# A change to a kernel

A Trainium2 kernel in raw Bass. Each change is traced through the code before it is run; then its result is given, and at the end why.

## The inputs

From the reference program:

~~~python
D_MODEL = 1024
BATCH = 1
SEQ = 512
DEPTH = 2
MLA_HEADS = 8
MLA_Q_LORA = 256
MLA_KV_LORA = 128
MLA_NOPE = 64
MLA_ROPE = 32
MLA_V = 64
MLA_WIDTH = MLA_HEADS * MLA_V
DIFF_HEADS = 4
DIFF_HEAD_DIM = 64
DIFF_WIDTH = DIFF_HEADS * 2 * DIFF_HEAD_DIM
DIFF_ROT = DIFF_HEAD_DIM // 4
ROPE_THETA = 500000.0
Q_BLOCK = 128
DEEPNORM_ALPHA = (2 * DEPTH) ** 0.25
DEEPNORM_BETA = (8 * DEPTH) ** -0.25
LN_EPS = 1e-5
RMS_EPS = 1e-6
IN_SPLITS = (MLA_Q_LORA, MLA_KV_LORA, MLA_ROPE, MLA_WIDTH,
             DIFF_WIDTH, DIFF_WIDTH, DIFF_WIDTH, DIFF_WIDTH, 2 * D_MODEL)
IN_COLS = sum(IN_SPLITS)
SSM_WIDTH = 512
SSM_GROUP = 16
SSM_GROUPS = SSM_WIDTH // SSM_GROUP
SSM_STATE = 64
LOG_DT_MIN = math.log(1e-3)
LOG_DT_MAX = math.log(1e-1)
ATTN_HEADS = 8
HEAD_DIM = 64
ATTN_WIDTH = ATTN_HEADS * HEAD_DIM
D_FF = 2816
FFN_RES = 0.5
N_SUB = 3
IN_WIDTH = SSM_WIDTH + 3 * ATTN_WIDTH + ATTN_HEADS + 2 * D_MODEL
_drawn_inputs = setup_inputs
def setup_inputs(seed=0):
    out = dict(first_inputs(seed))
    for name, value in second_inputs(seed + 1).items():
        if name != "x":
            out[name + "_2"] = value
    return out
def setup_inputs(seed=0):
    import zlib
    import numpy as np
    out = dict(_drawn_inputs(seed))
    spreads = {}
    factors = {'g_q': 8.0,
     'w_q_up': 3.417,
     'g_kv': 8.0,
     'w_kv_up': 3.075,
     'diff_lambda': 2.829,
     'g_diff': 8.0,
     'w_branch_a': 3.06,
     'b_merge': 8.0,
     'mod_b_2': 2.9,
     'norm_pre_2': 4.306,
     'norm_post_2': 5.621,
     'ssm_a_re_2': 200.0,
     'ssm_a_im_2': 65.64,
     'ssm_log_dt_2': 80.832,
     'ssm_b_re_2': 118.52,
     'ssm_b_im_2': 114.736,
     'ssm_c_re_2': 126.632,
     'ssm_c_im_2': 125.856}
    for name, (base, spread) in spreads.items():
        noise = np.random.default_rng([zlib.crc32(name.encode()), seed]).standard_normal(out[name].shape)
        drawn = base * np.exp(spread * noise) if base else spread * noise
        out[name] = __import__('jax').numpy.asarray(drawn.astype(out[name].dtype))
    for name, factor in factors.items():
        out[name] = (out[name] * factor).astype(out[name].dtype)
    return out
~~~

## The kernel

This version passes the check below. Parts that the changes do not touch are left out, as marked.

~~~python
import math
import numpy as np
import concourse.bass as bass
from concourse import mybir
from contextlib import ExitStack
F32 = mybir.dt.float32
F32R = mybir.dt.float32r
ALU = mybir.AluOpType
ACT = mybir.ActivationFunctionType
AX = mybir.AxisListType
P = 128
D = 1024
T = 512
DEPTH = 2
KT = D // P
# ... lines 16 to 35 left out
SW, SG, SN, SP_ = 512, 16, 16, 64
# ... lines 37 to 43 left out
NSUB = 3
MODC = NSUB * 3 * D
CH = 8
# ... lines 47 to 79 left out
class Ring:
    def __init__(self, raw, hi, lo):
        self.raw, self.hi, self.lo = raw, hi, lo
    def signals(self, sem):
        own = Ring(self.raw, self.hi, self.lo)
        own.load = [sem(f"w_load{s}") for s in range(RING)]
        own.hi_done, own.lo_done, own.used = sem("w_hi_done"), sem("w_lo_done"), sem("w_used")
        return own
class Signals:
    def __init__(self, nc, ctx, ring, tag):
        self.nc, self.ctx, self.tag, self.sems = nc, ctx, tag, []
        self.ring = ring.signals(self.sem)
        self.evac = [self.sem(f"evacuated{b}") for b in range(8)]
# ... lines 93 to 120 left out
def values(nc, pe, ring, b0, xh, xl, out, after=None):
# ... lines 122 to 153 left out
def first_block(nc, block, mem, consts, own, prev, after, bank, xT, xh, xl, l, w_in, g_q, w_q_up, g_kv, w_kv_up,
# ... lines 155 to 157 left out
    ring, evac, s_x, sem = own.ring, own.evac, own.x_ready, own.sem
# ... lines 159 to 177 left out
    SG = mem("SG", [P, 2 * TT, T], F32)
# ... lines 179 to 233 left out
    B_OUT = B_BB + NG1 + 1 + 4 * (KT - NG1 - 1)
    B_END = B_OUT + KT
# ... lines 236 to 268 left out
    before = [max((d for d in range(i) if slot_of[d] is not None and slot_of[d] == slot_of[i]), default=-1) for i in range(NCH)]
    load_at, at = [], 0
    for i in range(NCH):
# ... lines 272 to 276 left out
        load_at.append(min(at, B_END))
# ... lines 278 to 286 left out
    used, turn = [0] * 8, {}
    def hold(label, b):
        turn[label] = (b, used[b])
        used[b] += 1
    if prev is None:
# ... lines 292 to 335 left out
    turns = {n: [g for g in range(NGR) if turned_after[g] == n] for n in range(B_VD, B_END)}
# ... lines 337 to 362 left out
    own.used, own.end, own.spreads, own.s_spread = used, B_END, 2 + HD, s_spread
# ... lines 364 to 366 left out
    def free(pe, label):
        b, k = turn[label]
        if k:
            pe.wait_ge(evac[b], k)
        elif prev is not None:
            pe.wait_ge(prev.evac[b], prev.used[b])
        return bank[b]
    def held(label):
        return bank[turn[label][0]]
    def read(ins, label):
        return ins.then_inc(evac[turn[label][0]], 1)
    def wait_read(eng, label):
        b, k = turn[label]
        eng.wait_ge(evac[b], k + 1)
# ... lines 381 to 389 left out
    def _(sp):
# ... lines 391 to 404 left out
        def modulation(i):
# ... lines 406 to 408 left out
            elif i < 3:
                sp.wait_ge(s_cn, 3)
                sp.wait_ge(s_sums, 1)
            elif i < FIRST_CH:
                sp.wait_ge(ring.used, B_VD)
            elif slot < 7:
# ... lines 415 to 429 left out
        if prev is None:
# ... lines 431 to 434 left out
        for n in range(B_END):
            if n < RING and prev is not None:
                sp.wait_ge(prev.ring.lo_done, prev.end + n - (RING - 1))
            if n == B_QD:
                if prev is not None:
                    sp.wait_ge(prev.s_spread, prev.spreads)
# ... lines 441 to 447 left out
            if n == 2 * RING:
                if prev is not None:
                    sp.wait_ge(prev.ring.used, prev.end)
# ... lines 451 to 458 left out
        for i in range(NCH):
            if load_at[i] == B_END:
                modulation(i)
    @block.gpsimd
    def _(pool):
        if prev is None:
# ... lines 465 to 468 left out
        for n in range(B_END):
            if n < RING and prev is not None:
                pool.wait_ge(prev.ring.used, prev.end + n - (RING - 1))
            split_lo(nc, pool, ring, n, n % 4, width(n))
    @block.tensor
    def _(pe):
# ... lines 475 to 485 left out
        if prev is None:
# ... lines 487 to 702 left out
        def tile_sums(m):
            total, square = ((free(pe, x) if m == 0 else held(x)) for x in ("mean", "square"))
            deviated(pe, m)
            last = packed_sums(nc, total, xT[:, m, :], ones[:, 2, 0:32], m == 0, m == KT - 1)
# ... lines 707 to 711 left out
        for m in range(4, KT):
# ... lines 713 to 715 left out
            for k in range(KT):
                if m == 4 and k == 2:
                    nc.tensor.matmul(free(pe, "near"), ones[:, 1, :], xT[:, 0, :], start=True, stop=True).then_inc(s_stat, 1)
# ... lines 719 to 729 left out
    def _(act):
        def hi(n):
            if n < B_END:
# ... lines 733 to 735 left out
        if prev is None:
# ... lines 737 to 854 left out
        def hi_next(n):
            if after is not None:
                act.wait_ge(ring.used, B_END + n - (RING - 1))
                split_hi(nc, act, after.ring, n, 0, n, BLK)
        for m in range(KT):
# ... lines 860 to 866 left out
            nc.scalar.activation(lnq[m % 4][:, :], xT[:, m, :], ACT.Square).then_inc(s_act, 1)
        wait_read(act, "square")
        nc.scalar.activation(lstd[:, :], lvar[:, :], ACT.Sqrt, bias=eps[:, 2:3]).then_inc(s_std, 1)
        for m in range(KT):
            act.wait_ge(s_norm, m + 1)
            nc.scalar.activation(xT[:, m, :], xT[:, m, :], ACT.Identity, bias=vcol[:, V_LB + m:V_LB + m + 1]).then_inc(s_final, 1)
            if after is not None:
                act.wait_ge(s_final, m + 1)
                nc.scalar.activation(xh[:, m, :], xT[:, m, :], ACT.Copy).then_inc(s_high, 1)
# ... lines 876 to 878 left out
    def _(dve):
        step = Count(s_dve)
        V = nc.vector
        if prev is None:
            for i in range(KT):
                dve.wait_ge(s_xhi, i + 1)
                V.tensor_tensor(xl[:, i, :], held(("in", i)), xh[:, i, :].bitcast(F32), ALU.subtract).then_inc(s_x, 1)
                read(V.tensor_copy(xT[:, i, :], held(("in", i))), ("in", i))
# ... lines 887 to 894 left out
        V.tensor_reduce(lsum[:, :], lprod[:, :, :], AX.X, ALU.add).then_inc(s_lsum, 1)
# ... lines 896 to 898 left out
        def small_root(n, x, label, e):
# ... lines 900 to 904 left out
            read(V.scalar_tensor_tensor(y, held(label)[:, 0:k], e, y, ALU.add, ALU.mult), label)
            wait_read(dve, label)
            step.done(dve, V.tensor_scalar(y, y, -0.5, 1.5, ALU.mult, ALU.add))
# ... lines 908 to 910 left out
        step.done(dve, V.scalar_tensor_tensor(cs[:, :], cs[:, :], 1.0, vcol[:, V_C:V_C + KT], ALU.add, ALU.mult))
# ... lines 912 to 915 left out
        def rotate(x, label, r, cos, sin):
# ... lines 917 to 919 left out
            return V.tensor_tensor(x, x, tmp[r, :], ALU.add)
# ... lines 921 to 946 left out
        def chunk(i):
# ... lines 948 to 950 left out
            for k in range(2):
# ... lines 952 to 955 left out
                else:
                    ins = V.scalar_tensor_tensor(macc[:, :], w, cc, macc[:, :], ALU.mult, ALU.add)
# ... lines 958 to 969 left out
        def half_chunk(h):
# ... lines 971 to 977 left out
            else:
                dve.wait_ge(s_hused, h)
                ins = V.scalar_tensor_tensor(macc_c[:, :], w, cc, macc_c[:, :], ALU.mult, ALU.add)
            ins.then_inc(s_hused, 1)
        def gated(i):
            label = ("ga", i) if i < 4 else ("gb", i - 4)
            dve.wait_ge(s_th, i + 1)
            read(V.scalar_tensor_tensor(SG[:, i, :], SG[:, i, :], 1.0, held(label)[:, :], ALU.add, ALU.mult), label)
# ... lines 986 to 1017 left out
        def probs_d(j):
# ... lines 1019 to 1024 left out
            V.scalar_tensor_tensor(a[:, :], b[:, :], rinv[:, 1, 2 * j + 1:2 * j + 2], a[:, :], ALU.mult, ALU.add).then_inc(s_p, 1)
# ... lines 1026 to 1033 left out
        def taken(n):
# ... lines 1035 to 1037 left out
            if kind == "ba":
# ... lines 1039 to 1041 left out
                read(V.scalar_tensor_tensor(G1[m][:, :], G1[m][:, :], 1.0, held(label)[:, :], ALU.add, ALU.mult), label)
                wait_read(dve, label)
            if kind == "bb":
# ... lines 1045 to 1048 left out
                read(V.scalar_tensor_tensor(b[:, :], b[:, :], 1.0, held(label)[:, :], ALU.add, ALU.mult), label)
                wait_read(dve, label)
                step.done(dve, V.tensor_tensor(a[:, :], a[:, :], b[:, :], ALU.add))
# ... lines 1052 to 1090 left out
        def residual(m):
            dve.wait_ge(ring.used, B_OUT + m + 1)
            label = ("out", m)
            if m < 4:
                read(V.scalar_tensor_tensor(xT[:, m, :], xT[:, m, :], ALPHA, held(label)[:, :], ALU.mult, ALU.add), label)
            else:
                read(V.tensor_tensor(xT[:, m, :], xT[:, m, :], held(label)[:, :], ALU.add), label)
# ... lines 1098 to 1103 left out
        for m in range(4):
            residual(m)
# ... lines 1106 to 1114 left out
        for m in range(4):
            wait_read(dve, ("out", m))
            V.tensor_tensor(xT[:, m, :], xT[:, m, :], near, ALU.subtract).then_inc(s_dev, 1)
        for m in range(4, KT):
            ins = V.scalar_tensor_tensor(xT[:, m, :], xT[:, m, :], ALPHA, near, ALU.mult, ALU.subtract)
# ... lines 1120 to 1125 left out
        for m in range(4, KT):
            residual(m)
            if m == 6:
                mod_columns(NGR - 2)
            if m < 6:
                late_chunks(B_OUT + m + 1)
        mod_columns(NGR - 1)
        dve.wait_ge(s_stat, 2)
        read(V.tensor_copy(lmean[:, :], held("mean")[:, 0:P]), "mean")
        wait_read(dve, "mean")
        step.done(dve, V.tensor_tensor(lvar[:, :], lmean[:, :], lmean[:, :], ALU.mult))
        dve.wait_ge(s_stat, 3)
        read(V.tensor_tensor(lvar[:, :], held("square")[:, 0:P], lvar[:, :], ALU.subtract), "square")
        wait_read(dve, "square")
        dve.wait_ge(s_std, 2 + HD)
        step.done(dve, V.reciprocal(lstd[:, :], lstd[:, :]))
        step.done(dve, V.tensor_tensor(lnew[:, :], lstd[:, :], lstd[:, :], ALU.mult))
        step.done(dve, V.scalar_tensor_tensor(lnew[:, :], lvar[:, :], LN_EPS, lnew[:, :], ALU.add, ALU.mult))
        step.done(dve, V.tensor_scalar(lnew[:, :], lnew[:, :], -0.5, 1.5, ALU.mult, ALU.add))
        V.tensor_tensor(lstd[:, :], lstd[:, :], lnew[:, :], ALU.mult).then_inc(s_root, 1)
        dve.wait_ge(s_root, 2 + HD)
        V.scalar_tensor_tensor(lmean[:, :], lmean[:, :], -1.0, lstd[:, :], ALU.mult, ALU.mult).then_inc(s_root, 1)
        def normalise(m):
            x, g = xT[:, m, :], vcol[:, V_LG + m:V_LG + m + 1]
            ins = V.scalar_tensor_tensor(x, x, g, held("rstd")[:, :], ALU.mult, ALU.mult)
            if m == KT - 1:
                read(ins, "rstd")
                wait_read(dve, "rstd")
            else:
                step.done(dve, ins)
            if m == 0:
                dve.wait_ge(s_spread, 4 + HD)
            V.scalar_tensor_tensor(x, held("moved")[:, :], g, x, ALU.mult, ALU.add).then_inc(s_norm, 1)
        def low_next(m):
            if after is not None:
                dve.wait_ge(s_high, m + 1)
                V.tensor_tensor(xl[:, m, :], xT[:, m, :], xh[:, m, :].bitcast(F32), ALU.subtract).then_inc(after.x_ready, 1)
        dve.wait_ge(s_spread, 3 + HD)
        for m in range(KT):
            normalise(m)
            if m:
                low_next(m - 1)
        dve.wait_ge(s_norm, KT)
        low_next(KT - 1)
        read(V.memset(lnew[:, 0:1], 0.0), "moved")
LN2 = math.log(2.0)
LN2_HI = float(np.float32(0.693359375))
LN2_LO = LN2 - LN2_HI
TWO_PI = 2 * math.pi
PI2_A = 6.28125
PI2_B = 0.0019350051879882812
PI2_C = TWO_PI - PI2_A - PI2_B
ROUND = 12582912.0
PI_IN = 3.1415925
SECOND_SIGNALS = (
# ... lines 1181 to 1187 stand in the diff
    chunk_out=4, y_turned=4, gelu_square=4, gelu_arg=4, gelu_tanh=4, skip_added=4, z_split=4, f_split=1,
    f_logits=1, f_biased=1, f_exp=1, f_log=1, cum_ready=1, scores=HF * TT, maxima=HF * TT, probs=HF * TT,
    turned=HF * TT, attended=HF, o_high=HF // 2, merged=KT)
class SecondSignals(Signals):
    def __init__(self, nc, ctx, ring, tag, layer, mixer):
        Signals.__init__(self, nc, ctx, ring, tag)
# ... lines 1194 to 1200 stand in the diff
    ident, mask, ones, eps, u_dram, g_dram = consts
    ring, evac, s, since = own.ring, own.evac, own.s, own.since
    EXITS = 2 if after is None else NSUB
    E0 = 0 if prev is None else 1
    GP = NG // 2
    V_MB, V_NP, V_NQ, V_FB, NV = 0, 72, 96, 120, 121
    vrow = mem("vrow2", [P, P], F32)
    vcol = mem("vcol2", [P, P], F32)
    H2 = 32 + HF
    fb, modc, pre_s, ms, posts = carried
    post_s, post_next = (posts[i % 2] for i in (l, l + 1))
    prow = mem("prow", [P, P], F32)
    pcol = mem("pcol", [P, 3, GP], F32)
    ldt = mem("ldt", [P, 2], F32)
    Br, Bi = mem("Br", [P, GP, SG], F32), mem("Bi", [P, GP, SG], F32)
    fw = mem("fw", [P, KT, HF], F32)
    macc = [mem(f"th{i}", [P, T], F32) for i in range(2)]
    sqt = [mem(f"sqt{i}", [P, T], F32) for i in range(2)]
    acc, roots = mem("acc2", [P, T], F32), mem("rstd", [P, 4, P], F32)
    warm = mem("warm", [P, 1], F32)
    post_r, pre_r = roots[:, 0, :], roots[:, 1, :]
    ms_t = mem("ms_t", [P, P], F32, over="tables_sb", skip=8 * P)
    th = macc
    PX = macc + sqt
    dmat = mem("dmat", [P, CH, SG], F32, over="ones")
    Bbr, Bbi = mem("Bbr", [P, GP + 1, SG], F32), mem("Bbi", [P, GP + 1, SG], F32)
    ident_r, mask_r = mem("ident_r", [P, P], F32R, over="vrow2"), mem("mask_r", [P, P], F32R, over="prow")
    pick = mem("pick", [P, HF], F32R)
    mem.align()
    big = mem.at
    HH = mem("HH", [P, FT, T], F32R)
    HL = mem("HL", [P, FT, T], F32R)
    rows_out = mem("rows_out", [P, TT, D], F32, over="HH")
    y = mem("y", [P, KT, T], F32, over="xh")
    ysq = [mem(f"ysq{i}", [P, T], F32, over="xl", skip=4 * T * i) for i in range(2)]
    ycr = [mem(f"ycr{i}", [P, T], F32, over="xl", skip=4 * T * (2 + i)) for i in range(2)]
    tot = {x: mem(f"tot_{x}", [P, T], F32, over="xl", skip=4 * T * (4 + i)) for i, x in enumerate(("sq", "ysq", "ycr"))}
    mem.at = big
    QT = mem("QT2", [P, HF // 2, T], F32)
    KTr = mem("KT2", [P, HF // 2, T], F32)
    VT = mem("VT", [P, TT, SW], F32)
    Cr, Ci = mem("Cr", [P, GP, 9, SG], F32), mem("Ci", [P, GP, 9, SG], F32)
    Kn = mem("Kn", [P, CH, P], F32)
    Btr, Bti = mem("Btr", [P, GP, P], F32), mem("Bti", [P, GP, P], F32)
    Mt = mem("Mt", [P, NG, P], F32)
    us = mem("us", [P, 4, CH, NC], F32)
    PWr, PWi = mem("PWr", [P, CH, GP], F32), mem("PWi", [P, CH, GP], F32)
    places = dict(w1=0, w2=1, re=2, ex=3, co=4, s1=5, a=6, b=7, fr=8, fi=9, tx=10, dt=11, em1=11, kf=12, y=12, m2=12,
                  r=13, x=13, cm1=13, k=14, n=14, sh=14, ki=15, yr=15)
    def home(x):
        i = places[x]
        return dict(over="vcol2", skip=64 * i) if i < 8 else dict(over="ones", skip=64 * i)
# ... lines 1253 to 1285 left out
    used, turn = [0] * 8, {}
    def hold(label, b):
        turn[label] = (b, used[b])
        used[b] += 1
    def hold_loop(label, banks, times):
        turn[label] = {b: used[b] for b in banks}
        for b in banks:
            used[b] += times
    if prev is None:
# ... lines 1295 to 1306 left out
            hold((q, t), t)
    hold("f", 4)
    for t in range(4):
        hold(("v", t), t)
    NF = 2 * KT
    NFA = 10
    parts = [(f, range(a, b)) for i in range(0, NF - NFA, 3) for f, cuts in
             zip(range(NFA + i, NFA + i + 3), ((0, 3, 6, 8), (0, 3, 6, 8), (0, 4, 8))) for a, b in zip(cuts, cuts[1:])]
    hold(("g", 0), 0)
    hold(("g", 1), 1)
    for i in range(2):
        hold(("kt", i), 2 + i)
    for i in range(8):
        hold(("bt", i), 4 + i % 4)
    for i in range(2):
        hold(("xr", i), 4 + i)
        hold(("xi", i), 6 + i)
    for f in range(2, NFA):
        hold(("g", f), f % 4 if f < NFA - 2 else f - NFA + 8)
    NI = HF * TT
    NS = NI // 2
    YS = 2
    for f in range(NFA, NF):
        hold(("g", f), 7)
    for j in range(2 * YS + 16):
        hold(("t", j), 4)
    for i in range(4):
        hold(("y", i), 5)
    for i in range(4):
        hold(("yt", i), 5)
    for j in range(NI):
        hold(("s", j), j % 4)
        if j >= 2 * YS + 16:
            hold(("t", j), 4 + j % 2)
    for p in range(HF // 2):
        hold(("o", p), 6)
    for m in range(KT):
        for i, x in enumerate(("zv", "zg", "ab")):
            hold((x, m), 3 * (m % 2) + i)
    for m in range(KT):
        hold(("mo", m), m % 4)
    for label, b in (("sq1", 7), ("ysq1", 6), ("ycr1", 5), ("post1", 4), ("pre2", 7)):
        hold(label, b)
    hold_loop("in1", range(4), FT // 2)
    hold_loop("out1", range(2), KT // 2)
    if after is None:
        hold("sq2", 7)
        hold("post2", 4)
        for k, b in enumerate((0, 1, 2, 3, 5, 6, 7, 0)):
            hold(("out", k), b)
    else:
        hold("vec_next", 5)
# ... lines 1359 to 1364 stand in the diff
    def kept(f):
        return s[f"gate_out{staged[f]}"], 16 * (staged[0:f + 1].count(staged[f]))
    def place(j):
        p, q = divmod(j // 2, TT)
        return p, q, j % 2, 2 * p + j % 2
    def free(pe, label):
        b, k = turn[label]
        if k:
            pe.wait_ge(evac[b], k)
        elif prev is not None:
            pe.wait_ge(prev.evac[b], prev.bank_used[b])
        return bank[b]
    def held(label):
        return bank[turn[label][0]]
    def read(ins, label):
        return ins.then_inc(evac[turn[label][0]], 1)
    def wait_read(eng, label):
        b, k = turn[label]
        eng.wait_ge(evac[b], k + 1)
    def stage(i):
        return (s, i) if i < NSUB else (after.s, 0)
    def taken(i, m):
        if i == 1:
            b, k = turn[("mo", m)]
            return evac[b], k + 1
        return evac[m % 2], turn[f"out{i // 2}"][m % 2] + m // 2 + 1
    B_IN = (0, 44 + 32 + 16 + 32 + 8)
    B_OF = (B_IN[0] + 44, B_IN[1] + 44)
    B_U = B_OF[0] + 32
    B_K, B_Q, B_V, B_G = B_U + 4, B_U + 8, B_U + 12, B_U + 16
    B_MG = B_G + NF
    B_MO = B_MG + 2 * KT
    B_END = B_OF[1] + 32
    assert B_MO + 8 == B_IN[1]
    CUT = [0, 6, 12, 17, 22]
    def lay(ap):
        return ap[bass.ds(l, 1)].rearrange("a (k p) c -> p (a k) c", p=P)
    mix, glu, awo, mwo = lay(mix_w_in), lay(glu_w), lay(attn_w_out), lay(mix_w_out)
    fin = [ffn_w_in[bass.ds(l, 1), i].rearrange("a (k p) c -> p (a k) c", p=P) for i in range(2)]
    fout = [ffn_w_out[bass.ds(l, 1), i].rearrange("a (k p) c -> p (a k) c", p=P) for i in range(2)]
    def rows(ap, layer):
        if len(ap.shape) == 3:
            return ap[bass.ds(layer, 1)].rearrange("a i (k c) -> (a i k) c", c=P)
        return ap[bass.ds(layer, 1)].rearrange("a (k c) -> (a k) c", c=P)
    @block.sync
    def _(sp):
        def parameters():
            sp.dma_start(prow[0:GP, :].rearrange("g (h p) -> g h p", h=2), a_re[bass.ds(l, 1)].rearrange("a (h g) p -> (a g) h p", h=2)).then_inc(s["params_in"], 16)
            sp.dma_start(prow[GP:2 * GP, :].rearrange("g (h p) -> g h p", h=2), a_im[bass.ds(l, 1)].rearrange("a (h g) p -> (a g) h p", h=2)).then_inc(s["params_in"], 16)
            for dst, ap in ((Br, b_re), (Bi, b_im)):
                for h in range(2):
                    sp.dma_start(dst[h * SP_:(h + 1) * SP_, :, :], ap[bass.ds(l, 1), h * GP:(h + 1) * GP].rearrange("a g p n -> p (a g) n")).then_inc(s["params_in"], 16)
# ... lines 1417 to 1419 left out
            for a in range(4):
                own = ssm_d[bass.ds(l, 1)].rearrange("a (h q j m) -> a h q j m", h=2, q=2, j=CH)[:, a // 2, a % 2, :, :]
                sp.dma_start(dmat[32 * a:32 * a + SG, :, :], own.broadcast_to([SG, CH, SG])).then_inc(s["params_in"], 16)
        def ffn(sub):
            def hidden(i):
                for b in range(4):
                    col = i * (2 * P) + (b // 2 * P + b % 2 * FF)
                    cols = bass.ds(col, P) if not isinstance(i, int) else slice(col, col + P)
                    if sub == 0 and isinstance(i, int) and prev is not None:
                        sp.wait_ge(prev.ring.lo_done, B_END - RING + b + 1)
                    fetch(sp, ring, i * 4 + (B_IN[sub] + b), b, fin[sub][:, :, cols])
# ... lines 1431 to 1441 left out
        def gate(f):
            column(B_G + f, (M_GA, M_GB)[f % 2], KT - 1 - f // 2)
# ... lines 1444 to 1456 left out
        for m in range(4):
            column(B_U + m, M_U, m)
        for m in range(4):
            column(B_K + m, M_K, m)
        sp.wait_ge(ring.used, B_U)
# ... lines 1462 to 1472 left out
        uv = u_dram.rearrange("(g n) (s c) -> n s g c", n=SG, s=CH)
        for t in range(CH):
            sp.dma_start(U[t * SG:(t + 1) * SG, :, :], uv[:, t, :, :]).then_inc(s["u_in"], 16)
        def taps(*steps):
            for t in steps:
                for a in range(4):
                    to = Mt[t * SG:(t + 1) * SG, :, 0:(CH - t) * SG].rearrange("p (h q j) c -> p h q j c", h=2, q=2)[:, a // 2, a % 2, :, :]
                    sp.dma_start(to, Kn[32 * a:32 * a + SG, :, t * SG:P]).then_inc(s["m_in"], 16)
        for f in range(10):
            gate(f)
        sp.wait_ge(s["m_cleared"], since["m_cleared"] + 1)
        sp.wait_ge(s["skip_added"], since["skip_added"] + 4)
        for i in range(4):
            taps(2 * i, 2 * i + 1)
            gate(10 + i)
        for f in (14, 15):
            gate(f)
        for i in range(3):
            merge_block(i)
        for i in range(3, 10):
            merge_block(i)
        for f in (10, 11):
            sp.wait_ge(*kept(f))
        for m in range(2, KT):
            if m > 2:
                for i in range(2 * m + 4, 2 * m + 6):
                    if i < 2 * KT:
                        merge_block(i)
                    else:
                        column_out(i - 2 * KT)
            sp.wait_ge(s["merged"], since["merged"] + m - 1)
            for v in range(2):
                sp.dma_start(gr[m % 2 * 2 + v][:, :], g_dram[2 * (KT - 1 - m) + v]).then_inc(s[f"gate_in{m % 2}"], 16)
        for m in range(4, KT):
            column_out(m)
        ffn(1)
        if after is None:
            cuts = (0, 4, 6, 8)
            for a, b in zip(cuts, cuts[1:]):
                for k in range(a, b):
                    wait_read(sp, ("out", k))
                sp.dma_start(out[0][:, a * P:b * P].rearrange("(t p) d -> p t d", p=P), rows_out[:, :, a * P:b * P]).then_inc(s["out_written"], 16)
            sp.wait_ge(s["out_written"], 16 * (len(cuts) - 1))
    def loads(n, b):
        return n // 4 + (min(max((n - B_MG) // 4 + 1, 0), KT // 2) if b % 2 == 0 else 0)
    @block.gpsimd
    def _(pool):
        for b in range(4):
            if prev is not None:
                pool.wait_ge(prev.ring.used, B_END - RING + b + 1)
            split_lo(nc, pool, ring, b, b, BLK)
        def quads(first, end):
# ... lines 1525 to 1538 stand in the diff
            pe.wait_ge(ring.lo_done, n + 1)
            return ring.hi[b], ring.lo[b]
        def product(out, n, b, kt, x, x_lo, wait=None, off=0, k0=0, total=None, at=0):
            wh, wl = weights(n, b)
            total = total or kt
            for k in range(kt):
                if wait is not None:
                    pe.wait_ge(wait, at + k0 + k + 1)
                cc = slice(off + k * P, off + k * P + P)
                last = mm3(nc, out, wh[:, cc], wl[:, cc], x[:, k0 + k, :], x_lo[:, k0 + k, :],
                           k0 + k == 0, k0 + k == total - 1)
            return last
        def products(labels, n0, x, x_lo, at, banks=None):
            banks = banks or [free(pe, label) for label in labels]
            order = [(k, b) for k in range(KT - 2) for b in range(4)] + [(k, b) for b in range(4) for k in (KT - 2, KT - 1)]
            for k, b in order:
                if b == 0:
                    pe.wait_ge(s["h_split"], at + k + 1)
                wh, wl = weights(n0 + b, b) if k == 0 else (ring.hi[b], ring.lo[b])
                cc = slice(k * P, k * P + P)
                last = mm3(nc, banks[b], wh[:, cc], wl[:, cc], x[:, k, :], x_lo[:, k, :], k == 0, k == KT - 1)
                if k == KT - 1:
                    last.then_inc(ring.used, 1)
        def sums(out, x, start, stop):
            for g in range(TT):
                r = slice(32 * g, 32 * g + 32)
                last = nc.tensor.matmul(out[r, 0:P], ones[:, 2, 0:32], x[:, g * P:(g + 1) * P], start=start, stop=stop)
            return last
        def spread_root(n, label, r):
            out = free(pe, label)
            pe.wait_ge(s["root_ready"], n)
            for g in range(TT):
                one_row = ident[:, 32 * g:32 * g + 1].broadcast_to([P, P])
                last = nc.tensor.matmul(out[:, g * P:(g + 1) * P], one_row, r, start=True, stop=True)
            last.then_inc(s["root_spread"], 1)
        def entry_norm():
            out = free(pe, "norm0")
            for k in range(KT):
                pe.wait_ge(s["square"], k + 1)
                sums(out, sqt[k % 2], k == 0, k == KT - 1).then_inc(s["mean_ready" if k == KT - 1 else "square_taken"], 1)
            spread_root(1, "pre0", pre_r)
        def last_sums(i):
            pe.wait_ge(s["y_added"], 6 * i + 6)
            for label, x in ([("ysq", ysq), ("ycr", ycr), ("sq", sqt)] if i < EXITS else [("sq", sqt)]):
                sums(free(pe, f"{label}{i}"), tot[label], True, False)
            for label, x in ([("ysq", ysq), ("ycr", ycr), ("sq", sqt)] if i < EXITS else [("sq", sqt)]):
                if label == "sq":
                    pe.wait_ge(*taken(i, KT - 1))
                else:
                    pe.wait_ge(s["y_square" if label == "ysq" else "y_cross"], 8 * i + KT)
                last = sums(held(f"{label}{i}"), x[(KT - 1) % 2], False, True)
            last.then_inc(s["mean_ready"], 1)
        def exit_norm(i):
            last_sums(i)
            spread_root(2 * i + 2 - E0, f"post{i}", post_r)
            if i < EXITS:
# ... lines 1595 to 1598 left out
        if prev is None:
            turn_vectors("vec", s)
        def ffn(sub):
            if sub == 0 and prev is None:
                entry_norm()
            def hidden(i):
                for b in range(4):
                    pe.wait_ge(evac[b], i + turn[f"in{sub}"][b])
                    n = i * 4 + (B_IN[sub] + b)
                    product(bank[b], n, b, KT, xh, xl).then_inc(ring.used, 1)
            for b in range(4):
                if turn[f"in{sub}"][b]:
                    pe.wait_ge(evac[b], turn[f"in{sub}"][b])
                elif prev is not None:
                    pe.wait_ge(prev.evac[b], prev.bank_used[b])
            products(None, B_IN[sub], xh, xl, 16 * sub, bank[0:4])
            with nc.tensor.Fori(1, FT // 2) as i:
                hidden(i)
            for m in range(KT):
                pe.wait_ge(evac[m % 2], m // 2 + turn[f"out{sub}"][m % 2])
# ... lines 1619 to 1631 left out
        products([("u", t) for t in range(4)], B_U, xh, xl, 8)
# ... lines 1633 to 1647 left out
        def gate(f, ks=range(KT)):
            out = free(pe, ("g", f)) if 0 in ks else held(("g", f))
            wh, wl = weights(B_G + f, f % 4)
# ... lines 1651 to 1788 left out
        if after is None:
            for k in range(KT):
                pe.wait_ge(s["y_sum"], 8 * 2 + k + 1)
                to = free(pe, ("out", k))
                for t in range(TT):
                    last = nc.tensor.transpose(to[:, t * P:(t + 1) * P], xT[:, k, t * P:(t + 1) * P], ident)
                last.then_inc(s["out_turned"], 1)
    @block.scalar
    def _(act):
        def hi(n, i=None, step=0):
            b = n % 4
            if n >= B_END:
                if after is not None:
                    act.wait_ge(ring.used, n - (RING - 1))
                    split_hi(nc, act, after.ring, n - B_END, 0, b, BLK)
# ... lines 1804 to 1811 left out
        def take_y(i, m, src):
            if m >= 3:
                act.wait_ge(s["y_added"], 6 * i + m - 2)
            elif m == 0 and i:
# ... lines 1816 to 1818 left out
            if i < EXITS:
# ... lines 1820 to 1823 left out
        def exit_norm(i):
            act.wait_ge(s["mean_ready"], i + 2 - E0)
            root(post_r, f"sq{i}")
            if i < EXITS:
                act.wait_ge(s["new_mean"], i + 1)
                nc.scalar.activation(pre_r, ms[:, :], ACT.Sqrt, bias=eps[:, 0:1]).then_inc(s["pre_std"], 1)
        def shift(i, k):
# ... lines 1831 to 1835 left out
            nc.scalar.activation(xh[:, k, :], th[k % 2][:, :], ACT.Identity, bias=modc[:, at, 0, k:k + 1]).then_inc(to["h_high"], 1)
# ... lines 1837 to 1844 left out
        if prev is None:
            fetch_vectors(l, s)
        def ffn(sub):
            e = 4 * sub
            b_in, b_of, tin, tout = B_IN[sub], B_OF[sub], turn[f"in{sub}"], turn[f"out{sub}"]
# ... lines 1850 to 1866 left out
            for m in range(KT):
# ... lines 1868 to 1871 left out
                take_y(2 * sub, m, bank[m % 2]).then_inc(evac[m % 2], 1)
# ... lines 1873 to 1885 left out
        if prev is None:
            for k in range(KT):
                if k >= 2:
                    act.wait_ge(s["square_taken"], k - 1)
                nc.scalar.activation(sqt[k % 2][:, :], xT[:, k, :], ACT.Square).then_inc(s["square"], 1)
            act.wait_ge(s["mean_ready"], 1)
            root(pre_r, "norm0")
            for n in range(4):
                hi(B_IN[0] + n)
# ... lines 1895 to 1897 left out
        for t in range(4):
            act.wait_ge(ring.used, B_U + t + 1)
            read(nc.scalar.activation(us[:, t, :, :], held(("u", t)).rearrange("p (c s) -> p s c", s=CH), ACT.Copy), ("u", t))
            hi(B_U + 4 + t)
# ... lines 1902 to 1914 left out
        for t in range(3):
            hi(B_G + t)
        for t in range(4):
            act.wait_ge(ring.used, B_V + 4)
            read(nc.scalar.activation(VT[:, t, :], held(("v", t)), ACT.Copy), ("v", t))
            if t == 0:
                hi(B_G + 3)
        def gate(f):
            act.wait_ge(ring.used, B_G + f + 1)
# ... lines 1924 to 1930 left out
            hi(B_G + 4 + f)
# ... lines 1932 to 2017 left out
        else:
            for k in range(KT):
                act.wait_ge(s["out_turned"], k + 1)
                read(nc.scalar.activation(rows_out[:, :, k * P:(k + 1) * P], held(("out", k)).rearrange("p (t c) -> p t c", t=TT), ACT.Copy), ("out", k))
    @block.vector
    def _(dve):
# ... lines 2024 to 2032 left out
        MUL, ADD, SUB = ALU.mult, ALU.add, ALU.subtract
# ... lines 2034 to 2040 left out
        def take_vectors(layer, label, to, post):
# ... lines 2042 to 2048 left out
            stt(pre_s[:, :, :], modc[:, :, 1, :], 1.0, vcol[:, V_NP:V_NP + 24].rearrange("p (i k) -> p i k", i=NSUB), ADD, MUL)
            tt(post[:, :, :], modc[:, :, 2, :], vcol[:, V_NQ:V_NQ + 24].rearrange("p (i k) -> p i k", i=NSUB), MUL)
            ts(post[:, 0, :], post[:, 0, :], 0.5, MUL)
            V.tensor_scalar(post[:, 2, :], post[:, 2, :], 0.5, None, MUL).then_inc(to["post_ready"], 1)
        if prev is None:
            take_vectors(l, "vec", s, post_s)
        def cross(i, m):
            dve.wait_ge(s["y_scaled"], 8 * i + m + 1)
            to = tot["ycr"] if m == 0 else ycr[m % 2]
            V.tensor_tensor(to[:, :], y[:, m, :], xT[:, m, :], MUL).then_inc(s["y_cross"], 1)
        def added(i, m):
            b, k = taken(i, m)
            if i < EXITS:
                dve.wait_ge(s["y_cross"], 8 * i + m + 1)
                tt(tot["ycr"][:, :], tot["ycr"][:, :], ycr[m % 2][:, :], ADD)
                dve.wait_ge(s["y_square"], 8 * i + m + 1)
                tt(tot["ysq"][:, :], tot["ysq"][:, :], ysq[m % 2][:, :], ADD)
            dve.wait_ge(b, k)
            V.tensor_tensor(tot["sq"][:, :], tot["sq"][:, :], sqt[m % 2][:, :], ADD).then_inc(s["y_added"], 1)
            dve.wait_ge(s["y_added"], 6 * i + m)
        def entry_norm():
            wait_read(dve, "norm0")
            V.reciprocal(pre_r, pre_r).then_inc(s["root_ready"], 1)
            step.done(dve, V.tensor_copy(ms[:, :], held("norm0")[:, 0:P]))
            dve.wait_ge(s["root_spread"], 1)
            at = {}
            def scaled(k):
                ins = V.scalar_tensor_tensor(th[k % 2][:, :], xT[:, k, :], pre_s[:, 0, k:k + 1], held("pre0"), MUL, MUL)
                ins.then_inc(s["scaled"] if k < KT - 1 else evac[turn["pre0"][0]], 1)
            scaled(0)
            for k in range(KT):
                if k + 1 < KT:
                    if k:
                        dve.wait_ge(s["h_split"], k)
                    scaled(k + 1)
                low(0, k)
            dve.wait_ge(s["h_split"], KT)
        def low(i, k):
            to, at = stage(i)
            dve.wait_ge(to["h_high"], 8 * at + k + 1)
            V.scalar_tensor_tensor(xl[:, k, :], th[k % 2][:, :], modc[:, at, 0, k:k + 1], xh[:, k, :].bitcast(F32), ADD, SUB).then_inc(to["h_split"], 1)
        def exit_norm(i):
            label, nxt = f"post{i}", f"pre{i + 1}"
            wait_read(dve, f"sq{i}")
            V.reciprocal(post_r, post_r).then_inc(s["root_ready"], 1)
            if i < EXITS:
                dve.wait_ge(s["root_ready"], 2 * i + 2 - E0)
                a, b = f"ysq{i}", f"ycr{i}"
                read(V.tensor_tensor(ms_t[:, :], held(a)[:, 0:P], post_r, MUL), a)
                wait_read(dve, a)
                read(V.scalar_tensor_tensor(ms_t[:, :], held(b)[:, 0:P], 2.0, ms_t[:, :], MUL, ADD), b)
                wait_read(dve, b)
                tt(ms_t[:, :], ms_t[:, :], post_r, MUL)
                tt(ms[:, :], ms[:, :], ms_t[:, :], ADD)
                V.tensor_scalar(ms[:, :], ms[:, :], 0.0, None, ALU.max).then_inc(s["new_mean"], 1)
                dve.wait_ge(s["pre_std"], i + 1)
                V.reciprocal(pre_r, pre_r).then_inc(s["root_ready"], 1)
            dve.wait_ge(s["root_spread"], 2 * i + 2 - E0)
            at = {}
            def part(k):
# ... lines 2109 to 2114 stand in the diff
            def added(k):
                if k == KT - 1:
                    wait_read(dve, label)
                else:
                    dve.wait_ge(step.sem, at[k])
                V.tensor_tensor(xT[:, k, :], xT[:, k, :], y[:, k, :], ADD).then_inc(s["y_sum"], 1)
            def scaled(k):
                to, to_i = stage(i + 1)
                dve.wait_ge(s["y_sum"], 8 * i + k + 1)
                if k >= 2:
                    dve.wait_ge(to["h_split"], 8 * to_i + k - 1)
                ins = V.scalar_tensor_tensor(th[k % 2][:, :], xT[:, k, :], pre_s[:, to_i, k:k + 1], held(nxt), MUL, MUL)
                ins.then_inc(to["scaled"] if k < KT - 1 else evac[turn[nxt][0]], 1)
            part(0)
            if i == EXITS:
                for k in range(KT):
                    if k + 1 < KT:
                        part(k + 1)
# ... lines 2133 to 2145 stand in the diff
            dve.wait_ge(to["h_split"], 8 * to_i + KT)
        f = {x: t[:, :] for x, t in S.items()}
        are, aim, ld = (pcol[:, i, :] for i in range(3))
        def powers(pairs):
            for i, j in pairs:
                o, a, b = 8 - i - j, 8 - i, 8 - j
                cmul(PW0r[:, o, :], PW0i[:, o, :], PW0r[:, a, :], PW0i[:, a, :], PW0r[:, b, :], PW0i[:, b, :], f["w1"], f["w2"])
        def prepare(m):
            if m == 0:
                dve.wait_ge(s["vectors_turned"], 2)
                read(V.tensor_copy(pcol[:, :, :].rearrange("p i g -> p (i g)"), held("prow")[:, 0:3 * GP]), "prow")
                wait_read(dve, "prow")
                ts(f["kf"], ld, 1 / LN2, MUL)
                ts(f["kf"], f["kf"], ROUND, ADD)
                ts(f["kf"], f["kf"], -ROUND, ADD)
                stt(f["r"], f["kf"], -LN2_HI, ld, MUL, ADD)
                V.scalar_tensor_tensor(f["r"], f["kf"], -LN2_LO, f["r"], MUL, ADD).then_inc(s["r_ready"], 1)
                ts(f["k"], f["kf"], -127.0, ALU.max, 128.0, ALU.min)
                ts(f["k"], f["k"], 127.0, ADD)
                step.done(dve, V.tensor_copy(ki[:, :], f["k"]))
                ts(ki[:, :], ki[:, :], 23, ALU.logical_shift_left)
            if m == 1:
                dve.wait_ge(s["tanh_r"], since["tanh_r"] + 1)
                ts(f["w1"], f["tx"], -1.0, MUL, 1.0, ADD)
                step.done(dve, V.reciprocal(f["w1"], f["w1"]))
                stt(f["w2"], f["tx"], 1.0, f["w1"], ADD, MUL)
                tt(f["dt"], f["w2"], ki[:, :].bitcast(F32), MUL)
                ts(f["re"], are, -1e-4, ALU.min)
                tt(f["y"], aim, f["dt"], MUL)
                V.tensor_tensor(f["x"], f["re"], f["dt"], MUL).then_inc(s["x_ready"], 1)
                dve.wait_ge(s["x_ready"], since["x_ready"] + 1)
                ts(f["n"], f["y"], 1 / TWO_PI, MUL)
                ts(f["n"], f["n"], ROUND, ADD)
                ts(f["n"], f["n"], -ROUND, ADD)
                stt(f["yr"], f["n"], -PI2_A, f["y"], MUL, ADD)
                stt(f["yr"], f["n"], -PI2_B, f["yr"], MUL, ADD)
                stt(f["yr"], f["n"], -PI2_C, f["yr"], MUL, ADD)
                V.tensor_scalar(f["yr"], f["yr"], PI_IN, -PI_IN, ALU.min, ALU.max).then_inc(s["angle_ready"], 1)
            if m == 3:
                dve.wait_ge(s["tanh_x"], since["tanh_x"] + 1)
                ts(f["w1"], f["tx"], -1.0, MUL, 1.0, ADD)
                step.done(dve, V.reciprocal(f["w1"], f["w1"]))
                stt(f["em1"], f["tx"], 2.0, f["w1"], MUL, MUL)
                ts(f["ex"], f["em1"], 1.0, ADD)
                dve.wait_ge(s["sines"], since["sines"] + 2)
                stt(f["cm1"], f["sh"], -2.0, f["sh"], MUL, MUL)
                ts(f["co"], f["cm1"], 1.0, ADD)
                tt(f["w1"], f["em1"], f["co"], MUL)
                tt(f["a"], f["w1"], f["cm1"], ADD)
                tt(f["b"], f["ex"], f["s1"], MUL)
                tt(f["w1"], f["re"], f["re"], MUL)
                tt(f["w2"], aim, aim, MUL)
# ... lines 2198 to 2218 left out
        def ffn(sub):
            part = 2 * sub
            if sub == 0 and prev is None:
                entry_norm()
            tin = turn[f"in{sub}"]
            base = step.n
            def hidden(i):
                step.n = i * 2 + base
                for v in range(2):
                    t = th[v]
                    dve.wait_ge(s["tanh"], i * 2 + (FT * sub + v + 1))
                    V.scalar_tensor_tensor(t[:, :], t[:, :], 1.0, bank[2 * v], ADD, MUL).then_inc(evac[2 * v], 1)
                    dve.wait_ge(evac[2 * v], i + (tin[2 * v] + 1))
                    dve.wait_ge(ring.used, i * 4 + (B_IN[sub] + 2 * v + 2))
                    V.tensor_tensor(t[:, :], t[:, :], bank[2 * v + 1], MUL).then_inc(evac[2 * v + 1], 1)
                    dve.wait_ge(evac[2 * v + 1], i + (tin[2 * v + 1] + 1))
# ... lines 2235 to 2250 left out
            for m in range(KT):
                if part < EXITS:
# ... lines 2253 to 2255 left out
                if 0 < m < KT - 1:
                    added(part, m)
# ... lines 2258 to 2334 left out
        for a in range(4):
            own = Kn[32 * a:32 * a + SG, :, P - SG:P]
            V.tensor_tensor(own, own, dmat[32 * a:32 * a + SG, :, :], ADD).then_inc(s["skip_added"], 1)
# ... lines 2338 to 2427 left out
        for m in range(KT):
            cross(1, m)
            if 0 < m < KT - 1:
                added(1, m)
# ... lines 2432 to 2452 left out
def program(nc, out, arg):
# ... lines 2454 to 2458 left out
    with ctx:
# ... lines 2460 to 2470 left out
        xT = mem("xT", [P, KT, T], F32)
# ... lines 2472 to 2479 left out
        own = [Signals(nc, first_ctx, ring, f"_l{l}") for l in range(DEPTH)]
        block = work.enter_context(nc.Block())
        for l in range(DEPTH):
            mem.at, mem.tag = start, f"_l{l}"
            first_block(nc, block, mem, (ident, rot_a, rot_d, rope_dram, ones, eps), own[l], own[l - 1] if l else None,
                        own[l + 1] if l + 1 < DEPTH else None, bank, xT, xh, xl, l, *(arg[x] for x in FIRST), lam_dram,
# ... lines 2486 to 2488 left out
        numbers = [x.num for signals in own for x in signals.sems]
# ... lines 2490 to 2494 left out
        carried = (mem("fb", [P, 1], F32), mem("modc", [P, NSUB, 3, KT], F32), mem("pre_s", [P, NSUB, KT], F32),
                   mem("ms", [P, P], F32, over="tables_sb", skip=4 * P), [mem(f"post_s{i}", [P, NSUB, KT], F32) for i in range(DEPTH)])
        behind = mem.at
        second_ctx, work = ExitStack(), ExitStack()
        mixer = {x: second_ctx.enter_context(nc.semaphore(x)) for x in MIXER_SIGNALS}
        own = [SecondSignals(nc, second_ctx, ring, f"_s{l}", l, mixer) for l in range(DEPTH)]
        block = work.enter_context(nc.Block())
        for l in range(DEPTH):
            mem.at, mem.tag = behind, f"_s{l}"
            second_block(nc, block, mem, (ident, mask, ones, eps, u_dram, g_dram), own[l], own[l - 1] if l else None,
                         own[l + 1] if l + 1 < DEPTH else None, carried, out, bank, xT, xh, xl, l, *(arg[x] for x in SECOND), mod_cols)
# ... lines 2506 to 2527 left out
~~~

## The check

Each version is built for the chip and then run in the instruction-level simulator with its race detector on. The run must end, and the outputs must be finite and agree with the reference within bounds. A version can fail by a data race, a semaphore race, a deadlock, NaN or inf, wrong values, a read of memory that it has not written, or a refusal by the build. The simulator fills memory that was never written with NaN and refuses most reads of bytes that still belong to an earlier tile. The race detector takes semaphore waits and drains, with what follows from them, as order. Queue order serves between TensorE's matmuls and transposes, except in the row-tile case below; on another engine it does not order a compute instruction's write after an earlier compute instruction's read, whatever the distance. It also counts as data races, when nothing orders them, two engines on one PSUM bank and 32-partition quadrant, reads included; two matmuls from different row tiles of one tiling mode into one bank and quadrant; and two Pool instructions in which different Q7 cores both read or both write the same 16 partitions, the cores being counted from each operand's start partition. A wait on an engine's compute instruction covers its earlier compute instructions. Most reads of SBUF or PSUM bytes last written under another tensor's name are refused, padding included.

## Change 1, to the kernel above

~~~diff
--- before.py
+++ after.py
@@ -1181,7 +1181,7 @@
     "vectors_in", "vectors_turned", "modulation", "h_split", "square", "square_taken", "y_scaled", "y_square",
     "y_cross", "mean_ready", "root_ready", "root_spread", "tanh", "hidden", "m_in", "gate_out0",
     "gate_out1", "gate_in0", "gate_in1", "y_sum", "dve_step", "tables", "pre_std", "post_ready", "scaled", "new_mean",
-    "h_high", "y_added", "out_turned", "out_written")
+    "h_high", "y_added", "y_part", "out_turned", "out_written")
 MIXER_SIGNALS = dict(
     params_in=192, dt_spread=1, tanh_r=1, tanh_x=1, sines=2, r_ready=1, x_ready=1, angle_ready=1, c_rows=64,
     c_turned=2, b_powers=2, b_turned=8, c_powers=2, k_taps=2, m_cleared=1, u_out=16, u_in=128, injected=4, states=4,
@@ -1194,7 +1194,7 @@
         self.s = {x: self.sem(x) for x in SECOND_SIGNALS}
         self.s.update(mixer)
         self.since = {x: n * layer for x, n in MIXER_SIGNALS.items()}
-        self.bank_used = None
+        self.bank_used, self.y_ready, self.y = None, None, None
 def second_block(nc, block, mem, consts, own, prev, after, carried, out, bank, xT, xh, xl, l, mod_b, norm_pre,
                  norm_post, ffn_w_in, ffn_w_out, mix_w_in, forget_b, a_re, a_im, log_dt, b_re, b_im,
                  c_re, c_im, ssm_d, glu_w, attn_w_out, mix_w_out, mod_cols):
@@ -1359,6 +1359,8 @@
         for label, b in (("sq2", 7), ("ysq2", 6), ("ycr2", 5), ("post2", 4), ("pre3", 7)):
             hold(label, b)
     own.bank_used = used
+    own.y_ready = [(evac[turn[f"post{i}"][0]], turn[f"post{i}"][1] + 1) for i in range(NSUB)]
+    own.y = y
     staged = [0, 0, 0, 0, 0, 1, 0, 1, 0, 1, 0, 1]
     def buffer(f):
         return stg[staged[f]]
@@ -1525,14 +1527,27 @@
             with nc.gpsimd.Fori(0, (end - first) // 4) as i:
                 for b in range(4):
                     split_lo(nc, pool, ring, i * 4 + (first + b), b, BLK)
-        quads(4, B_G + 4)
+        def residual(of, i):
+            for k in range(KT):
+                if k < KT - 1:
+                    pool.wait_ge(of.s["y_part"], 7 * i + k + 1)
+                else:
+                    pool.wait_ge(*of.y_ready[i])
+                nc.gpsimd.tensor_tensor(xT[:, k, :], xT[:, k, :], of.y[:, k, :], ALU.add).then_inc(of.s["y_sum"], 1)
+        if prev is not None:
+            residual(prev, 2)
+        quads(4, B_U + 4)
+        residual(own, 0)
+        quads(B_U + 4, B_G + 4)
         for b in range(2):
             split_lo(nc, pool, ring, B_G + 4 + b, b, BLK)
         pool.wait_ge(s["b_turned"], since["b_turned"] + 8)
         nc.gpsimd.memset(Mt[:, :, :].rearrange("p g c -> p (g c)"), 0.0).then_inc(s["m_cleared"], 1)
         for b in range(2, 4):
             split_lo(nc, pool, ring, B_G + 4 + b, b, BLK)
-        quads(B_G + 8, B_END)
+        quads(B_G + 8, B_IN[1] + 4)
+        residual(own, 1)
+        quads(B_IN[1] + 4, B_END)
     @block.tensor
     def _(pe):
         def weights(n, b):
@@ -2109,6 +2124,8 @@
                 ins = V.tensor_tensor(y[:, k, :], y[:, k, :], held(label), MUL)
                 if k == KT - 1:
                     read(ins, label)
+                elif i < EXITS:
+                    ins.then_inc(s["y_part"], 1)
                 else:
                     step.mark(ins)
                     at[k] = step.n
@@ -2133,13 +2150,11 @@
                     added(k)
                 dve.wait_ge(s["y_sum"], 8 * i + KT)
                 return
-            added(0)
             dve.wait_ge(s["root_spread"], 2 * i + 3 - E0)
             scaled(0)
             for k in range(KT):
                 if k + 1 < KT:
                     part(k + 1)
-                    added(k + 1)
                     scaled(k + 1)
                 low(i + 1, k)
             to, to_i = stage(i + 1)
~~~

### Trace

1. Hunks, in order.
- SECOND_SIGNALS gains "y_part", one new semaphore per layer.
- SecondSignals gains attributes y_ready and y, both None at first.
- After the holds, `own.y_ready` lists (evac semaphore, count) for post0, post1 and post2, and `own.y = y`.
- Pool gains `residual(of, i)`: eight adds xT[:, k, :] += of.y[:, k, :]. It is placed after the first four split_lo (prev, 2), after quads(4, B_U + 4) (own, 0), and after quads(B_G + 8, B_IN[1] + 4) (own, 1). The quads are cut to match.
- DVE `part(k)`: for i < EXITS and k < 7 the increment goes to y_part instead of step.
- DVE `added(0)` and `added(k + 1)` leave the i < EXITS path.

2. Names and build. The pool function runs after own.y and own.y_ready are set, and prev's were set when layer 0 was built. post0, post1 and post2 are all needed: post1 is held always, and post2 in both branches of `if after is None`. The hold of post0 is in omitted lines, but exit_norm already uses that label. The new semaphores number two in all. The four printed lines of SECOND_SIGNALS make 30 names, so with ring and evac a layer takes about 46. Two layers plus the mixer's set stay well under the 256 that the Trainium skill gives on its main page.

3. Is the operand legal? xT and y are F32 SBUF tensors [P, KT, T], and each slice is [128, 512] from partition 0. GpSimd tensor_tensor on SBUF is allowed and touches no PSUM. All Q7 cores see the same partition split in every operand, so no two cores share 16 partitions.

4. Piece counts for quads. B_U = 44 + 32 = 76, B_G = 92, B_MG = 108, B_MO = 124, B_IN[1] = 132, B_END = 208. The old range 4..96 is now 4..80 (19 trips) and 80..96 (4 trips). The old 100..208 is now 100..136 (9) and 136..208 (18). All are whole quads and no piece is skipped or repeated.

5. y_part counts. Layer 0 has EXITS = 3. Exit 0 gives 1..7, exit 1 gives 8..14, exit 2 gives 15..21. Pool waits 7*i + k + 1: for i = 0, k = 0 it is 1; i = 1, k = 3 it is 11; i = 2, k = 6 it is 21. Layer 1 has EXITS = 2, so only 14 are made, and Pool there calls only residual(own, 0) and (own, 1). The numbers agree. For k = 7, `read(ins, label)` raises evac of the post bank to turn + 1, exactly y_ready.

6. Can another increment meet that evac wait? The bank's next holder starts with `free`, which waits for count k, so PE cannot hand the bank on before this read. Earlier increments preceded PE's write of post. The threshold needs the DVE read, as it did for the removed `wait_read(dve, label)`.

7. y_sum counts. Pool raises 1..8 for exit 0, 9..16 for exit 1, and in layer 0 17..24 for exit 2, through `of.s`. DVE's scaled(k) waits 8*i + k + 1. In layer 1, exit 2 is still done by DVE with `added`, raising 17..24. Do two engines raise one semaphore without order? DVE's scaled(7) of exit 1 waits for 16, so all of Pool's increments are in before DVE's first. PE's `y_sum` wait at 16 + k + 1 remains clean.

8. The data chain. part(k) writes y[k] on DVE; y_part or evac; Pool reads y[k] and xT[k] and writes xT[k]; y_sum; scaled(k) reads xT[k] on DVE. Pool's write of xT[k] against DVE's earlier `cross(i, m)` reads of xT: these precede part(k) on DVE, and a wait on an engine's compute instruction covers its earlier compute instructions. The ACT squares of xT at entry reach DVE through mean_ready and the norm, so they are ordered too.

9. y lies over xh, so does a later writer beat Pool's read? ACT's shift writes xh[:, k, :] from th[k % 2], which scaled(k) on DVE produces; scaled(k) waited for y_sum 8*i + k + 1, hence for Pool's read of y[k]. The wait itself in shift is among omitted lines, but its input forces it. Under which name? Pool in layer 1 uses `of.y`, layer 0's handle, whose bytes layer 0's part(k) last wrote. xh[k] of other indices touches other bytes.

10. What did the removed `added` order besides xT? `dve.wait_ge(step.sem, at[k])` and the y_sum wait covered DVE's own earlier reads of th before scaled writes it. Now scaled(0) waits y_sum, whose Pool add waited part(0), which covers every earlier DVE instruction. For scaled(4), part(4) follows low(2), so th[0]'s last DVE reader is covered, besides the h_split wait. low's writes of xl over tot, ysq and ycr stay behind the same waits. The step counter loses marks at build time only; `at` is read solely by added, which runs only for i == EXITS, where marks remain.

11. Does Pool block anything while it waits in residual? At exit 0 Pool has split lo for 76..79 already. These need ring.used up to 76, met by the last output product of ffn 0, before the exit norm's end. Piece 80 needs piece 76 used, and `products` of B_U finishes a piece only after all eight h_split, so 80 could not have started earlier. The deferral loses nothing. At exit 1, 132..135 need used up to 132, met by the last "mo" product; 136 needs ffn 1's first products, again after h_split. At the layer boundary, 0..3 wait prev.ring.used up to 208, and 4 needs a product of layer 1.

12. Is there a cycle through hi? split_lo of 79, 135 and the next layer's 0..3 also need ACT's high halves. The printed `hi(n)` for n >= B_END waits `ring.used, n - (RING - 1)`, reaching B_END. Whether ACT issues those four before its shifts is in lines left out; if it issued them after a shift, Pool would stand before the residual that the shift needs. The printed mixer shows the four-ahead pattern (`hi(B_U + 4 + t)` after the read of piece t), which likely puts 76..79 before the shifts. The cuts at + 4 match this. No printed line makes a cycle.

13. DVE waits root_spread for pre before y_sum. PE's spread of pre needs root_ready from DVE's `V.reciprocal(pre_r, pre_r)`, issued before part(0). Pool's add 0 needs only part(0). That order is free of a cycle. The Mt memset now comes after residual(own, 0); b_turned comes from mixer work after that exit or independent of it, so it delays nothing that the exit needs.

14. Weighing: values are the same fp32 sums, counts match on every trip printed, and the aliasing is held by y_sum. The riskiest new access is Pool's read of y[k] over xh, closed by `dve.wait_ge(s["y_sum"], 8 * i + k + 1)` in scaled. The remaining doubt is a deadlock through the unseen place of the four ahead `hi` calls. The forecast is a pass.

Verdict before the run: it passes the check (chance of passing: 82 in 100).

### Result

The version passed the check. It also gave the right result on a Trainium2 chip.

## Why change 1 passed

A near version read memory that it had not written, or went out of bounds:

~~~text
RuntimeError: Attempt to read data for sbuf tensor y_s1_17964 (id: 347) accessed memory that's potentially conflicting with
  - y_s0_10744 (line 2466, 
~~~

From that version to this one:

~~~diff
--- before.py
+++ after.py
@@ -1195,5 +1195,5 @@
         self.s.update(mixer)
         self.since = {x: n * layer for x, n in MIXER_SIGNALS.items()}
-        self.bank_used, self.y_ready = None, None
+        self.bank_used, self.y_ready, self.y = None, None, None
 def second_block(nc, block, mem, consts, own, prev, after, carried, out, bank, xT, xh, xl, l, mod_b, norm_pre,
                  norm_post, ffn_w_in, ffn_w_out, mix_w_in, forget_b, a_re, a_im, log_dt, b_re, b_im,
@@ -1361,4 +1361,5 @@
     own.bank_used = used
     own.y_ready = [(evac[turn[f"post{i}"][0]], turn[f"post{i}"][1] + 1) for i in range(NSUB)]
+    own.y = y
     staged = [0, 0, 0, 0, 0, 1, 0, 1, 0, 1, 0, 1]
     def buffer(f):
@@ -1533,5 +1534,5 @@
                 else:
                     pool.wait_ge(*of.y_ready[i])
-                nc.gpsimd.tensor_tensor(xT[:, k, :], xT[:, k, :], y[:, k, :], ALU.add).then_inc(of.s["y_sum"], 1)
+                nc.gpsimd.tensor_tensor(xT[:, k, :], xT[:, k, :], of.y[:, k, :], ALU.add).then_inc(of.s["y_sum"], 1)
         if prev is not None:
             residual(prev, 2)
~~~

The easiest place to break is the hand-over between layers. Layer 1's Pool program runs `residual(prev, 2)`, which adds bytes that layer 0's DVE wrote in `part(k)` under layer 0's tensor. Every layer makes its own `y` with `mem("y", ..., over="xh")`, so two names lie over one place.

The check refuses most reads of bytes last written under another tensor's name. `own.y = y` and `of.y[:, k, :]` keep the writer's handle, so Pool reads under the name that wrote.

The near version read plain `y`, which is layer 1's tensor inside layer 1's function. Its message names exactly that pair: a read of `y_s1_17964` conflicting with `y_s0_10744`. The lines that differ touch nothing but the handle. The rule comes from the check and the message. Both names use the same `over="xh"`, so the near version likely reads the right bytes on a chip; not run.

The rest is held by counts. Pool waits for `y_part` at 7 * i + k + 1, and for the post bank's `evac` at k = 7. DVE's `scaled(k)` waits for `y_sum` at 8 * i + k + 1, so xT[k] is complete and y[k] has been read before the next `th` exists for ACT to write into xh.

The trace in hindsight. The forecast was right. Step 9 decided it: "layer 0's handle, whose bytes layer 0's part(k) last wrote" is the point on which the near version failed.

Step 2 is false where it says the lines "make 30 names": with `y_part` they make 31. The layer's total of about 46 still stands if RING is 4. Step 5 is also false where it says that layer 1's Pool "calls only residual(own, 0) and (own, 1)": under `if prev is not None:` it calls `residual(prev, 2)` too. That call waits on layer 0's `y_part`, so the counts hold.

Recounted and correct: pieces 76, 92, 108, 124, 132, 208; trips 19, 4, 9, 18; `y_part` 21 and 14.

Among the points inferred because they stand in left-out lines are: in step 12 the place of the `hi` calls for 76..79, in step 9 the wait in `shift`, and in step 13 the source of b_turned. The pass settles the deadlock doubt for this program; the chip's right result supports it there.

To carry over. When one layer's program takes over an access to a buffer that the previous layer wrote, and each layer declares its own tensor over the same bytes, check that the read uses the writer's handle as well as the writer's semaphores and counts.
